# A change to a kernel

A Trainium2 kernel in Tile. Each change is traced through the code before it is run; then its result is given, and at the end why.

## The inputs

From the reference program:

~~~python
D_MODEL = 1024
BATCH = 1
SEQ = 2048
DEPTH = 1
DEC_BATCH = 1
DEC_SEQ = 512
PAST_LEN = 128
N_META = 16
GRID_W = 64
NA_HEADS = 8
NA_HEAD_DIM = 64
NA_WIDTH = NA_HEADS * NA_HEAD_DIM
NA_WIN_ROWS = 8
NA_WIN_COLS = 16
WA_Q_HEADS = 8
WA_KV_HEADS = 2
WA_HEAD_DIM = 64
WA_WIDTH = WA_Q_HEADS * WA_HEAD_DIM
WA_KV_WIDTH = WA_KV_HEADS * WA_HEAD_DIM
WINDOW = 128
BLOCK = 128
T5_BUCKETS = 32
T5_MAX_DIST = 128
RMS_EPS = 1e-6
NEG_INF = -1e30
IN_SIZES = (NA_WIDTH, NA_WIDTH, NA_WIDTH, NA_WIDTH,
            WA_WIDTH, WA_KV_WIDTH, WA_KV_WIDTH, WA_WIDTH,
            D_MODEL, D_MODEL)
IN_WIDTH = sum(IN_SIZES)
kernel_name = 'hybrid_na_window_gqa_encoder'
_drawn_inputs = setup_inputs
def setup_inputs(seed: int = 0) -> dict:
    key = jax.random.key(seed)
    ks = jax.random.split(key, 12)
    nrm = jax.random.normal
    return {
        'x_prompt': nrm(ks[0], (BATCH, SEQ, D_MODEL), jnp.float32),
        'x_sample': nrm(ks[1], (DEC_BATCH, DEC_SEQ, D_MODEL), jnp.float32),
        'meta_tokens': nrm(ks[2], (N_META, D_MODEL), jnp.float32),
        'norm_g': 1.0 + 0.05 * nrm(ks[3], (DEPTH, D_MODEL), jnp.float32),
        'w_in': nrm(ks[4], (DEPTH, D_MODEL, IN_WIDTH), jnp.float32) * D_MODEL ** -0.5,
        'na_rpb': 0.5 * nrm(ks[5], (DEPTH, NA_HEADS, 2 * NA_WIN_ROWS - 1, 2 * NA_WIN_COLS - 1), jnp.float32),
        'sink_logit': nrm(ks[6], (DEPTH, WA_Q_HEADS), jnp.float32),
        'w_proj_a': nrm(ks[7], (DEPTH, NA_WIDTH, D_MODEL), jnp.float32) * NA_WIDTH ** -0.5,
        'w_proj_b': nrm(ks[8], (DEPTH, WA_WIDTH, D_MODEL), jnp.float32) * WA_WIDTH ** -0.5,
        'w_out': nrm(ks[9], (DEPTH, D_MODEL, D_MODEL), jnp.float32) * D_MODEL ** -0.5,
        't5_bias': 0.5 * nrm(ks[10], (T5_BUCKETS, WA_Q_HEADS), jnp.float32),
        'final_g': 1.0 + 0.05 * nrm(ks[11], (D_MODEL,), jnp.float32),
    }
def setup_inputs(seed=0):
    import zlib
    import numpy as np
    out = dict(_drawn_inputs(seed))
    spreads = {}
    factors = {'meta_tokens': 3.479, 'norm_g': 8.0, 'na_rpb': 2.69, 'sink_logit': 8.0, 't5_bias': 3.852}
    for name, (base, spread) in spreads.items():
        noise = np.random.default_rng([zlib.crc32(name.encode()), seed]).standard_normal(out[name].shape)
        drawn = base * np.exp(spread * noise) if base else spread * noise
        out[name] = __import__('jax').numpy.asarray(drawn.astype(out[name].dtype))
    for name, factor in factors.items():
        out[name] = (out[name] * factor).astype(out[name].dtype)
    return out
~~~

## The kernel

This version passes the check below. Parts that the changes do not touch are left out, as marked.

~~~python
from contextlib import ExitStack, nullcontext
from itertools import chain, islice
import concourse.bass as bass
import concourse.tile as tile
from concourse import mybir
from concourse.masks import make_identity
from concourse._compat import with_exitstack
F32 = mybir.dt.float32
F32R = mybir.dt.float32r
I32 = mybir.dt.int32
AF = mybir.ActivationFunctionType
ALU = mybir.AluOpType
PSUM = bass.MemoryType.PSUM
DRAM = bass.MemoryType.DRAM
P = 128
D_MODEL = 1024
KT = D_MODEL // P
N_META = 16
GRID_W = 64
# ... lines 20 to 22 left out
WTOK = 512
# ... lines 24 to 26 left out
CG = ((0, 24), (8, 32), (24, 32), (40, 24))
META_COLS = (8, 24, 40)
# ... lines 29 to 66 left out
def encoder_block(ctx: ExitStack, tc: tile.TileContext, xT, x_end, w_in, w_pa, w_pb, w_o, norm_g, final_g,
# ... lines 68 to 70 left out
    dram = ctx.enter_context(tc.tile_pool(name="dram", bufs=1, space=DRAM))
# ... lines 72 to 74 left out
    qb_d = {(w, p): dt(f"qb{w}{p}", [P, 2, WTOK]) for w in range(NWIN) for p in range(4)}
    ka_d = [dt(f"ka{p}", [P, 2, TOK]) for p in range(4)]
    kam_d = [dt(f"kam{p}", [P, 2, GRID_W]) for p in range(4)]
    kb_d = dt("kb", [P, 2, 2, TOK])
    kbm_d = dt("kbm", [P, 2, 2, EXTRA])
    va_d = [dt(f"va{p}", [2, TOK // GRID_W * 8, 8, P]) for p in range(4)]
    va0_d = [dt(f"va0{p}", [2, P, 6, P]) for p in range(4)]
    vrow_d = [dt(f"vrow{p}", [8, 8, 2, P]) for p in range(4)]
    vb_d = dt("vb", [TOK, 2, P])
    vbm_d = dt("vbm", [N_META, 2, P])
    z_d = {(b, w, p): dt(f"z{b}{w}{p}", [P, WTOK]) for b in "ab" for w in range(NWIN) for p in range(4)}
    pre_d = dt("pre", [P, 4, 7, WTOK])
    wo_d = [dt(f"wo{c}", [P, 2, KT, WTOK]) for c in range(2)]
    g_d = {(b, w, f): dt(f"g{b}{w}{f}", [P, WTOK]) for b in "ab" for w in range(NWIN) for f in range(KT)}
# ... lines 89 to 95 stand in the diff
    ng = const.tile([P, KT], F32, name="ng")
    nc.scalar.dma_start(ng, norm_g)
    fg = const.tile([P, KT], F32, name="fg")
    nc.scalar.dma_start(fg, final_g)
    def f32(ap):
        return ap.bitcast(F32)
    last_move = [None]
    def move(out, in_):
        last_move[0] = nc.sync.dma_start(*(f32(a) if a.dtype == F32R else a for a in (out, in_)))
        return last_move[0]
    def mm3(ps, wh, wl, uh, ul, first, last):
        nc.tensor.matmul(ps, wh, uh, start=first, stop=False)
        nc.tensor.matmul(ps, wh, ul, start=False, stop=False)
        nc.tensor.matmul(ps, wl, uh, start=False, stop=last)
    def rsqrt(small, sq, m, nc_):
        ve, hv, r, t = (small.tile([P, 8], F32, tag=f"rs{i}", name=f"rs{i}")[:m, :nc_] for i in range(4))
        nc.vector.tensor_scalar(ve, sq, 1.0 / D_MODEL, EPS, ALU.mult, ALU.add)
        nc.vector.tensor_scalar(r.bitcast(I32), ve.bitcast(I32), 1, None, ALU.arith_shift_right)
        nc.vector.tensor_scalar(r.bitcast(I32), r.bitcast(I32), -1.0, float(0x5F3759DF), ALU.mult, ALU.add)
        nc.vector.tensor_scalar(hv, ve, -0.5, None, ALU.mult)
        for _ in range(3):
            if nc_ == 1:
                nc.vector.scalar_tensor_tensor(t, r, hv, r, ALU.mult, ALU.mult)
            else:
                nc.vector.tensor_mul(t, r, hv)
# ... lines 121 to 132 stand in the diff
                             ident[:m, None, :m].broadcast_to([m, nc_, m]),
                             r[:m, :, None].broadcast_to([m, nc_, m]))
    def spread(psum, tag, dg, m, nc_):
# ... lines 136 to 141 stand in the diff
    def fetch_w(src):
        raw = wpool.tile([P, KT * P], F32, tag="wraw", name="wraw")
        if len(src.shape) == 3:
            move(raw.rearrange("p (a f) -> p a f", a=2), src.rearrange("a p f -> p a f"))
        else:
            move(raw, src)
        return raw
    def split_part(h, l, r, eng=None):
        nc.scalar.copy(h, r)
        low[0] = (eng or lo_eng[0]).tensor_sub(l, r, f32(h)).ins
    def split_w(raw, engines=()):
        wt = wpool.tile([P, 2, KT * P], F32R, tag="wt", name="wt")
        for i, c in enumerate(range(0, KT * P, 4 * P)):
            split_part(wt[:, 0, c : c + 4 * P], wt[:, 1, c : c + 4 * P], raw[:, c : c + 4 * P], *engines[i : i + 1])
        return wt
    class Weights:
        def __init__(self, srcs):
# ... lines 159 to 161 left out
            self.split(0)
# ... lines 163 to 165 left out
        def split(self, i):
            if i < len(self.srcs):
                self.wt[i] = split_w(self.raw.pop(i))
        def next(self):
# ... lines 170 to 172 left out
            self.split(i + 1)
            return self.wt.pop(i)
    last = ExitStack()
    uxp = last.enter_context(tc.tile_pool(name="uxp", bufs=1, side="right"))
    ev = last.enter_context(tc.tile_pool(name="ev", bufs=4, side="right"))
    UW = WTOK + N_META
    PITCH = WTOK + GRID_W
    def split(out_h, out_l, src, scale=None):
        if scale is None:
            nc.scalar.copy(out_h, src)
            nc.vector.tensor_sub(out_l, src, f32(out_h))
        else:
            nc.scalar.mul(out_h, src, scale)
            nc.vector.scalar_tensor_tensor(out_l, src, scale, f32(out_h), ALU.mult, ALU.subtract)
    def project(wt, u, c0, n, pool, tag):
        ps = pool.tile([P, WTOK], F32, tag=tag, name="mm")
        for k in range(KT):
            s = slice(k * P, (k + 1) * P)
            mm3(ps[:, :n], wt[:, 0, s], wt[:, 1, s], u[0][:, k, c0 : c0 + n], u[1][:, k, c0 : c0 + n],
                k == 0, k == KT - 1)
# ... lines 193 to 200 left out
    def combine(dst, ps, other):
        if other is None:
            nc.scalar.copy(dst, ps)
        else:
            mark[0] = other[0](dst, ps, other[1]).ins
    def put_act(dst, func, ps, other):
        t = ev.tile([P, 2, WTOK], F32, tag="ev", name="eva")[:, 0, :]
# ... lines 208 to 211 left out
        if func == AF.Tanh:
            nc.scalar.activation(t, src, func, scale=0.5)
            nc.vector.tensor_scalar(t, t, 0.5, 0.5, ALU.mult, ALU.add)
# ... lines 215 to 220 left out
        for ps in project(wt, u, 0, WTOK, pool, tag):
# ... lines 222 to 225 left out
    up = sb.enter_context(tc.tile_pool(name="up", bufs=1))
    st = sb.enter_context(tc.tile_pool(name="st", bufs=2))
    ph.enter_context(tc.manual_schedule(engines={mybir.EngineType.PE, mybir.EngineType.SP}))
    ps_mm = ph.enter_context(tc.tile_pool(name="ps_mm", bufs=5, space=PSUM))
    ps_t = ph.enter_context(tc.tile_pool(name="ps_t", bufs=3, space=PSUM))
    def operand(i, shape, name):
        return (up if i < 5 else uxp).tile(shape, F32R, tag=f"u{i}", name=name)
    def prep_last(meta):
        w = NWIN - 1
        uh, ul = (operand(i, [P, KT, PITCH], f"u4{i}") for i in (5, 6))
        us[w] = (uh, ul, us[w][2] if w in us else uxp.tile([P, UW + N_META], F32, tag="rs4", name="rs4")[:, :UW])
        rs = us[w][2]
        for k in range(0, KT, 2):
            rows = xT[k * P : (k + 2) * P]
            xt = ev.tile([P, 2, WTOK], F32, tag="ev", name="xt")
            move(xt, rows[:, w * WTOK : (w + 1) * WTOK].rearrange("(k p) t -> p k t", p=P))
            if meta and k == 0:
                xm = st.tile([P, KT, N_META], F32, tag="xm", name="xm", bufs=1)
                move(xm, xT[:, TOK:].rearrange("(k p) t -> p k t", p=P))
            for j in range(2):
# ... lines 246 to 248 left out
                nc.vector.scalar_tensor_tensor(ul[:, k + j, :WTOK], xt[:, j, :], g, f32(h), ALU.mult, ALU.subtract)
            if meta:
                nc.scalar.activation(xt, xt, AF.Square)
                if k == 0:
                    nc.vector.tensor_add(rs[:, :WTOK], xt[:, 0, :], xt[:, 1, :])
                else:
                    for j in range(2):
                        nc.vector.tensor_add(rs[:, :WTOK], rs[:, :WTOK], xt[:, j, :])
        if not meta:
            return
        t = ev.tile([P, WTOK], F32, tag="t", name="xms", bufs=3)
        a, b = (t[:, i * P : (i + 1) * P].rearrange("p (k m) -> p k m", m=N_META) for i in range(2))
        nc.vector.tensor_mul(a, xm, ng[:, :, None].broadcast_to([P, KT, N_META]))
        mh, ml = uh[:, :, WTOK:UW], ul[:, :, WTOK:UW]
        nc.scalar.copy(mh, a)
        nc.vector.tensor_sub(ml, a, f32(mh))
        nc.scalar.activation(b, xm, AF.Square)
        for n in (4, 2):
            nc.vector.tensor_add(b[:, :n], b[:, :n], b[:, n : 2 * n])
        nc.vector.tensor_add(rs[:, WTOK:], b[:, 0], b[:, 1])
        yield
        sq = st.tile([P, 32], F32, tag="sq", name="sq", bufs=1)[:, :5]
        nc.vector.memset(sq, 1.0)
        v = ps_t.tile([P, WTOK], F32, tag="vt", name="fin_v")
        for c in range(4):
            nc.tensor.matmul(v[:, c : c + 1], rs[:, c * P : (c + 1) * P], ones[:, 0:1], start=True, stop=True)
        nc.tensor.matmul(v[:N_META, 4:5], rs[:, WTOK:], ones[:, 0:1], start=True, stop=True)
        nc.scalar.copy(sq[:, :4], v[:, :4])
        nc.scalar.copy(sq[:N_META, 4:5], v[:N_META, 4:5])
        r = rsqrt(uxp, sq, P, 5)
        dgs = [ev.tile([P, WTOK], F32, tag="t", name="rs_dg", bufs=3) for _ in range(2)]
        diagonal(dgs[0], r[:, :4], P)
        diagonal(dgs[1], r[:N_META, 4:5], N_META)
        yield
        for dg, c0, m, nc_ in (dgs[0], 0, P, 4), (dgs[1], WTOK, N_META, 1):
            nc.scalar.copy(rs[:, c0 : c0 + nc_ * m], spread(ps_t, "vt", dg, m, nc_)[:, : nc_ * m])
        yield
    b11, b12, b21, b22 = range(4)
    def scale(x, kk, j, rss):
        g = ng[:, kk + 4 * (j // 2) : kk + 4 * (j // 2) + 1]
        nc.vector.scalar_tensor_tensor(x, x, g, rss[j % 2], ALU.mult, ALU.mult)
    def part(ops, i, kk, src):
        h = ops[i][:, 0, kk, :]
        nc.scalar.copy(h, src)
# ... lines 293 to 303 left out
    def prep_first(sp, wa, loaded):
        sub = nc.vector.tensor_sub
        tts = sp.tile([P, 2, WTOK], F32, tag="tt", name="tt")
        rss = [sp.tile([P, WTOK], F32, tag=f"rs{i}", name=f"rsp{i}") for i in range(2)]
        xs = [st.tile([P, 4, WTOK], F32, tag="x0", name="x0", bufs=1)]
# ... lines 309 to 318 left out
        for i, eng in ((1, nc.gpsimd), (0, nc.vector)):
            for j in (i, 2 + i):
                for kk in (0, 2):
                    sq = ev.tile([P, 2, WTOK], F32, tag="ev", name="sq")
                    nc.scalar.activation(sq, xs[j][:, kk : kk + 2], AF.Square)
                    if j == i and kk == 0:
                        eng.tensor_add(rss[i], sq[:, 0, :], sq[:, 1, :])
                    else:
                        for y in range(2):
                            eng.tensor_add(rss[i], rss[i], sq[:, y, :])
        yield
        v = ps_t.tile([P, WTOK], F32, tag="vt", name="fin_v")
        for i in range(2):
            for c in range(4):
                nc.tensor.matmul(v[:, 4 * i + c : 4 * i + c + 1], rss[i][:, c * P : (c + 1) * P], ones[:, 0:1],
                                 start=True, stop=True)
        r = rsqrt(uxp, v[:, :8], P, 8)
        dgs = [ev.tile([P, WTOK], F32, tag="t", name="rs_dg", bufs=3) for _ in range(2)]
        for i in range(2):
            diagonal(dgs[i], r[:, 4 * i : 4 * i + 4], P)
        yield
        for i in range(2):
            nc.scalar.copy(rss[i], spread(ps_t, "vt", dgs[i], P, 4))
        yield
        ops = operands(wa)
        for kk in range(4):
            x = [t[:, kk] for t in xs]
            t1, t3, t2, t4 = x[b12], tts[:, 0, :], tts[:, 1, :], x[b21]
            with after_mark():
                scale(x[b12], kk, b12, rss)
                scale(x[b22], kk, b22, rss)
                sub(t3, x[b22], x[b12])
            yield
            with after_mark():
                scale(x[b11], kk, b11, rss)
# ... lines 354 to 356 left out
            yield
            with after_mark():
                sub(t2, x[b22], t1)
                part(ops, 3, kk, t1)
                scale(x[b21], kk, b21, rss)
            yield
            with after_mark():
                part(ops, 2, kk, t2)
                part(ops, 1, kk, x[b21])
                sub(t4, x[b21], t2)
            yield
# ... lines 368 to 397 stand in the diff
                move(x0[:, 2 * half : 2 * half + 2],
# ... lines 399 to 409 stand in the diff
                scale(x[j], kk, j, rss)
            nc.vector.tensor_sub(tt[:, 0], x[b22], x[b12])
            nc.vector.tensor_sub(x[b12], x[b12], x[b11])
            nc.vector.tensor_sub(tt[:, 1], x[b22], x[b12])
            t4 = ev.tile([P, 2, WTOK], F32, tag="ev", name="t4")[:, 0]
            nc.vector.tensor_sub(t4, x[b21], tt[:, 1])
            yield
            move(pre_d[:, kk, 0:4], x0)
            move(pre_d[:, kk, 4:6], tt)
            move(pre_d[:, kk, 6], t4)
            yield
    def prep_end():
        t = st.tile([P, 4, WTOK], F32R, tag="x0", name="wos", bufs=1)
        for c in range(2):
            for k in range(KT):
# ... lines 425 to 432 left out
    def prep_second(sp, wa):
        ts = []
        def load(kk):
# ... lines 436 to 438 left out
            ts.append(t)
# ... lines 440 to 442 left out
        x3 = st.tile([P, 4, WTOK], F32, tag="x0", name="x0", bufs=1)
        yield
        ops = operands(wa)
        for kk in range(4):
            for i, j in (4, 3), (0, 0), (3, 1), (2, 4), (1, 2):
                with after_mark():
                    part(ops, i, kk, ts[kk][:, j])
# ... lines 450 to 460 left out
    def later(steps, fn, *args):
        queue.append([steps, fn, args])
    def tick():
# ... lines 464 to 467 left out
        for _, fn, args in due:
            fn(*args)
    def put_q(br, w, p, ps, other):
        src = ps
        if other is not None:
            src = ev.tile([P, WTOK], F32, tag="t", name="tq", bufs=3)
            combine(src, ps, other)
        e = ev.tile([P, 2, WTOK], F32R, tag="ev", name="evq")
# ... lines 476 to 480 left out
        split(hi, lo, src)
# ... lines 482 to 485 left out
    def put_k(br, w, p, src):
        e = ev.tile([P, 2, WTOK], F32R, tag="ev", name="evk")
        split(e[:, 0, :], e[:, 1, :], src, 0.125)
        ws = slice(w * WTOK, (w + 1) * WTOK)
# ... lines 490 to 494 left out
    km = st.tile([P, 2, GRID_W], F32R, tag="km", name="km", bufs=1)
    def put_k_meta(br, p, src):
        c0, n = (META_COLS[0], len(META_COLS)) if br == "a" else (0, 1)
        if p == 0:
            nc.vector.memset(f32(km), 0.0)
        hi, lo = (km[:, i, c0 : c0 + n * N_META].rearrange("p (n m) -> p n m", m=N_META) for i in range(2))
        split(hi, lo, src[:, None, :].broadcast_to([P, n, N_META]), 0.125)
# ... lines 502 to 506 left out
    def transposed(dst, src, nch, n):
        tp = ps_t.tile([P, WTOK], F32, tag="vt", name="vt")
        for c in range(nch):
            nc.tensor.transpose(tp[:n, c * P : (c + 1) * P], src[:, c * P : c * P + n], ident)
        tv = tp[:n, : nch * P].rearrange("p (c g f) -> p c g f", g=2, f=64)
        dv = dst[:n, :, :nch].rearrange("p g c (h f) -> p c g h f", h=2)
        split(dv[:, :, :, 0, :], dv[:, :, :, 1, :], tv)
    def put_v_blocks(br, w, p, t):
        e = ev.tile([P, 2, WTOK], F32R, tag="ev", name="evv").rearrange("p i t -> p (i t)")
        ev4 = e.rearrange("p (b i f) -> p b i f", i=2, f=32)
        h, l = ev4[:, :, 0], ev4[:, :, 1]
        for x in range(2) if br == "a" else ():
            c = slice(x * 256, (x + 1) * 256)
# ... lines 520 to 522 left out
        nc.scalar.copy(h, f32(l))
# ... lines 524 to 526 left out
    def store_v_blocks(br, w, p, e, q):
        rows, g, f0 = slice(32 * q, 32 * q + 32), q // 2, q % 2 * 32
        for x in range(2):
# ... lines 530 to 533 left out
            else:
                c0 = 64 * x + f0
# ... lines 536 to 539 left out
        vn = ev.tile([P, 2, 4, P], F32R, tag="ev", name="vn")
# ... lines 541 to 617 left out
    def alone(f, wt, held):
        w = NWIN - 1
        u = us[w]
        rs = u[2]
# ... lines 622 to 632 left out
        for c0, n in (0, 256), (256, 272):
# ... lines 634 to 675 left out
        yield dict(x1=x1, p6=x2[:, :, lo], p5=x2[:, :, hi], p7=x3,
                   p4=x4[:, :, lo], p3=x4[:, :, hi])
    def sides_first(raws, x1):
        ss = [t[:, i] for t in (ev.tile([P, 2, WTOK], F32, tag="ev", name="s") for _ in range(2)) for i in range(2)]
        steps = sides(raws, x1, ss, nc.vector, None)
# ... lines 681 to 686 left out
        for kk in range(4):
# ... lines 688 to 692 left out
    def bank(name):
        return ps_mm.tile([P, WTOK], F32, tag="mm", name=name)
# ... lines 695 to 707 left out
    def pairs(pp, wa, wb, fs, a, x, raw1, ahead, at, opening):
        u = us[wa]
        add = nc.vector.tensor_add
        tail = None
        def close(f1, f2, x, a, e, u2):
# ... lines 713 to 715 left out
            store(f1, wb, e, (add, u2))
        def step(j, place):
            if (j, place) in at:
                next(ahead)
        lag[0] = 2
        raws = [fetch_pair(pp, fs[1], raw1)]
        for j, (f1, f2) in enumerate(fs):
            end = j + 1 == len(fs)
            step(j, 0)
            pool = ev if end else pp[1]
# ... lines 726 to 729 left out
            if j + 2 < len(fs):
                raws.append(fetch_pair(pp, fs[j + 2]))
# ... lines 732 to 734 left out
            if end:
                opening()
                g, b = bank("pg"), bank("pb")
# ... lines 738 to 740 left out
            e = bank("pe")
            product(e, x["p5"], u[3], True)
            if not end:
                with tc.issue_after(copied[0]):
                    nxt = sides_next(pp, raws.pop(0))
# ... lines 746 to 748 left out
            if not end:
                store(f2, wb, e, (add, u3))
                tail = (f1, f2, x, a, e, u2)
                x = nxt
        def last_sum():
            add(u2, e, u2)
            store(f1, wb, b, (add, u2))
        return (lambda: store(f2, wb, e, (add, u3)), lambda: store(f2, wa, g, (add, u3)), last_sum)
    def beside(fs, raws, wts, own, wa, steps, at):
        held = [own, None if own is None else []]
# ... lines 759 to 761 left out
        at = list(at)
        q = 0
        for i, f in enumerate(fs):
            if i:
                wts.append(split_w(raws[i + 1]))
                if i + 3 < len(ws):
                    raws.append(fetch_w(w_in[ws[i + 3]]))
            for _ in alone(f, wts[i], held):
# ... lines 770 to 776 left out
                while at and at[0] <= q:
                    at.pop(0)
                    next(steps)
                tick()
        for r in steps:
# ... lines 782 to 785 left out
        a = begin(both[0][0], wa, wts[-1], us[wa], ev)
        with tc.issue_after(copied[0]):
            for _ in steps:
# ... lines 789 to 795 left out
    def start_w(fs):
# ... lines 797 to 799 left out
        raws.append(fetch_w(w_in[fs[1]]))
        raws.append(fetch_w(w_in[fs[2]]))
        yield
        wts.append(split_w(raws[1]))
        raws.append(fetch_w(w_in[fs[3]]))
        yield
    def pass_(wa, a, first, raw1, ahead, extra, opening):
        with ExitStack() as pp:
            pool = [pp.enter_context(tc.tile_pool(name=f"p{i}", bufs=1, reuse_waits="tile")) for i in range(3)]
            return pairs(pool, wa, wa + 1, both, a, first.send(pool[2]), raw1, ahead, extra, opening)
    w0 = start_w(firsts)
    raws, wts = next(w0)
    own = prep_last(True)
    next(own)
    with tc.tile_pool(name="sp", bufs=1, reuse_waits="tile") as sp:
        loaded = []
        steps = prep_first(sp, 0, loaded)
        next(w0)
        next(steps)
        next(w0)
        loaded.append(last_move[0])
# ... lines 821 to 827 stand in the diff
    raws, wts = opened
    next(w0)
    with tc.tile_pool(name="sp", bufs=1, reuse_waits="tile") as sp:
        steps = prep_second(sp, 2)
        next(steps)
        for fn in finals:
            fn()
        next(w0)
        begun = beside(rest, raws, wts, None, 2, steps, range(1, 25, 3))
    srcs = [w_in[f] for f in range(GA, 42)]
    for w in range(NWIN):
        srcs += [x[f : f + 2] for x in (w_pa, w_pb) for f in range(0, KT, 2)]
        if w < NWIN - 1:
            srcs += [w_o[f] for f in range(KT)]
# ... lines 842 to 846 left out
    finals = pass_(2, *begun, prep_end(), [(j + (i != 1), i) for j in range(2 * KT) for i in (1, 0, 2)], open_weights)
# ... lines 848 to 850 left out
    def scores_max(s, n, bias):
        nm = at.tile([P, 1], F32, tag="nm", name="nm", bufs=8)
        nc.vector.tensor_tensor_reduce(s[:, :n], s[:, :n], bias, -1.0, 3.0e38, ALU.add, ALU.min, nm)
        return nm
    def sums_of():
        return at.tile([P, 2], F32, tag="sm", name="sm", bufs=8)
    def exps(out, s, nm, sm):
        nc.scalar.activation(out, s, AF.Exp, bias=nm, scale=-1.0, accum_out=sm)
# ... lines 859 to 862 left out
    def normalise(out, pr, rd, on_act=False):
        if on_act:
            nc.scalar.mul(out, pr, rd)
        else:
            nc.vector.tensor_scalar(out, pr, rd, None, ALU.mult)
    def y_split(br, w, p, y32, eng=nc.gpsimd):
# ... lines 869 to 871 left out
        nc.scalar.copy(yh[:, p, :], y32)
        eng.tensor_sub(yl[:, p, :], y32, f32(yh[:, p, :]))
    turn = [0]
    def unit_a(w, p, h, g, sh):
# ... lines 876 to 880 left out
        c0, C = CG[g]
        n = R * C
        nb, kb = C // 8, R * 8
        hs = slice(64 * h, 64 * h + 64)
        qs = slice(g * P, (g + 1) * P)
        if g == 0 and h == 0:
            q = sh["q"] = ld.tile([P, 2, 2, WTOK], F32R, tag="q", name="q")
            move(q.rearrange("p h i t -> p h (i t)"), qa_d[w, p].rearrange("(h d) j x -> (d j) h x", h=2))
        if g == 0 and h == 1:
            z = sh["z"] = ld.tile([P, WTOK], F32, tag="z", name="z")
            move(z, z_d["a", w, p])
        if g == 0:
            kd = sh["kd"] = ld.tile([P, R, GRID_W], F32R, tag="kd", name="kd")
            move(kd[:, 1:, :].rearrange("p r c -> p (r c)"),
                 ka_d[p][hs].rearrange("d i t -> (d i) t")[:, t0 : t0 + nt])
            move(kd[:, 0, :], kam_d[p][hs].rearrange("d i t -> (d i) t"))
            v = sh["v"] = ld.tile([P, 8, P], F32R, tag="v", name="v", bufs=3)
# ... lines 898 to 903 left out
            b = sh["b"] = ld.tile([P, a_kind_width(2)], F32, tag="ba", name="ba")
            move(b[:, : a_kind_width(kind)], bias_a[kind][2 * p + h])
        q, kd, v, z, bias = (sh.get(x) for x in ("q", "kd", "v", "z", "b"))
        yield
        if g == 0 and h == 0:
            sh["y"] = at.tile([P, WTOK], F32, tag="y32", name="y32")
        y32 = sh["y"]
# ... lines 911 to 914 left out
        nc.tensor.matmul(sv, q[:, h, 0, qs], kd[:, :, c0 : c0 + C], start=True, stop=False)
        nc.tensor.matmul(sv, q[:, h, 1, qs], kd[:, :, c0 : c0 + C], start=False, stop=True)
# ... lines 917 to 923 left out
        if w == 0:
# ... lines 925 to 928 left out
            m0 = META_COLS[(0, 0, 1, 2)[g]] - c0
# ... lines 930 to 940 left out
        for i, (x, _) in enumerate(blocks):
# ... lines 942 to 947 left out
        if g == 1:
            sh["o"] = ps_o.tile([P, WTOK], F32, tag="o", name="oa")
# ... lines 950 to 969 left out
    def unit_b(w, gh, n, i, sh):
# ... lines 971 to 973 left out
        gs = slice(64 * gh, 64 * gh + 64)
# ... lines 975 to 977 left out
        qs = slice(n * P, (n + 1) * P)
        if n == 0 and i == 0:
            v = sh["v"] = ld.tile([P, (thi - tlo) // P, P], F32R, tag="v", name="vb", bufs=3)
            move(v, vb_d[tlo:thi, gh, :].rearrange("(b p) f -> p b f", p=P))
        if n == 0 and i == 0:
            q = sh["q"] = ld.tile([P, 2, 2, WTOK], F32R, tag="q", name="q")
            for j in range(2):
                move(q[:, j], qb_d[w, p + j].rearrange("(h d) i t -> (d i) h t", h=2))
            bt = sh["b"] = ld.tile([P, 2, 2, EXTRA + 3 * P + N_META], F32, tag="ba", name="bb")
# ... lines 987 to 989 left out
        if n == 0 and first:
            bt0 = sh["b0", i] = ld.tile([P, 2, EXTRA + 2 * P + N_META], F32, tag="b0", name="bb0")
            move(bt0[:, :, : EXTRA + 2 * P], bias_b0[p])
            move(bt0[:, 0, EXTRA + 2 * P :], bias_b0[p][:, 0, :N_META])
        if n == 2:
            z = sh["z", i] = ld.tile([P, WTOK], F32, tag="z", name="z")
            move(z, z_d["b", w, p])
        if i == 0:
            kt = sh["k"] = ld.tile([P, 2, EXTRA + 3 * P + N_META], F32R, tag="kd", name="kbt")
# ... lines 999 to 1002 left out
        kt, q, z = sh["k"], sh["q"][:, i], sh.get(("z", i))
        yield
        if n == 0:
            sh["y", i] = at.tile([P, WTOK], F32, tag="y32", name="y32")
        y32 = sh["y", i]
        bt = sh["b0", i] if first else sh["b"][:, i]
        prs = at.tile([P, 2 * HALF], F32, tag="pr", name="prs", bufs=3)
        cols = slice(HALF - ncol, HALF), slice(HALF, HALF + ncol)
# ... lines 1011 to 1014 left out
        for h in range(2):
# ... lines 1016 to 1018 left out
            ks = slice(N_META * (1 - h), N_META * (1 - h) + ncol)
            nc.tensor.matmul(s[:, :ncol], q[:, h, qs], kt[:, 0, ks], start=True, stop=False)
            nc.tensor.matmul(s[:, :ncol], q[:, h, qs], kt[:, 1, ks], start=False, stop=True)
            nm = scores_max(s, ncol, bt[:, h, ks])
# ... lines 1023 to 1028 left out
        slots = [("k", j) for j in range(nbk)] + [("m", 0)]
        parts = []
        c0 = 6 * ((2 * n + i) % 2)
        for half in range(0, len(slots), 2):
            tp = ps_p.tile([P, WTOK], F32, tag="tp", name="tp")
            part = slots[half : half + 2]
            nk = sum(1 for t, _ in part if t == "k")
            for m, (t, j) in enumerate(part):
                c = 2 * m * P
                if t == "k":
                    for h in range(2):
                        nc.tensor.transpose(tp[:, c + h * P : c + (h + 1) * P],
                                            prs[:, k0[h] + j * P : k0[h] + (j + 1) * P], ident)
                else:
                    nc.tensor.transpose(tp[: 2 * N_META, c : c + P], prs[:, HALF - N_META : HALF + N_META], ident)
            if nk:
                x = slice(c0 + 2 * half, c0 + 2 * half + 2 * nk)
                tb = tp[:, : nk * 2 * P].rearrange("p (b t) -> p b t", t=P)
                nc.scalar.copy(ph_[:, x], tb)
                nc.vector.tensor_sub(pl_[:, x], tb, f32(ph_[:, x]))
            for m, (t, j) in enumerate(part):
                c = slice(2 * m * P, 2 * (m + 1) * P)
                if t == "k":
                    x = slice(c0 + 2 * (half + m), c0 + 2 * (half + m) + 2)
                    parts.append((j, *(t[:, x].rearrange("p b t -> p (b t)") for t in (ph_, pl_))))
                else:
                    pm = pms[(2 * n + i) % 2]
                    tm = tp[:32, c.start : c.start + P]
                    nc.scalar.copy(pm[0:32], tm)
                    nc.vector.tensor_sub(pm[32:64], tm, f32(pm[0:32]))
                    nc.scalar.copy(pm[64:96], f32(pm[0:32]))
        yield
        o = ps_o.tile([P, WTOK], F32, tag="o", name="ob")
        for m, (j, hi, lo) in enumerate(parts):
            vb = sh["v"][:, (b0 - tlo) // P + j, :]
# ... lines 1064 to 1070 left out
        nc.scalar.copy(ol, o[64:128, : 2 * P])
        for h in range(2):
            hs = slice(64 * h, 64 * h + 64)
            nc.vector.tensor_add(y32[hs, qs], o[:64, h * P : (h + 1) * P], ol[:, h * P : (h + 1) * P])
        if n == 3:
            eng = nc.vector if w == NWIN - 1 and gh else nc.gpsimd
            eng.tensor_mul(y32, y32, z)
            y_split("b", w, p, y32, eng)
        yield
    pools = {}
    def last_gates():
        w = NWIN - 1
        for f in range(GA, 42):
            wt = weights.next()
# ... lines 1085 to 1092 stand in the diff
        move(t, src)
        return t
    def dense_pa(w):
        yh, yl = ys["a", w]
        for f in range(KT):
            if f % 2 == 0:
                wt = weights.next()
            sg = gated("sga", g_d["a", w, f])
            ps = ps_d.tile([P, WTOK], F32, tag="d", name="psa")
            for k in range(4):
                s = slice((4 * (f % 2) + k) * P, (4 * (f % 2) + k + 1) * P)
                mm3(ps, wt[:, 0, s], wt[:, 1, s], yh[:, k, :], yl[:, k, :], k == 0, k == 3)
                if k % 2:
                    yield
            ta = acc["t", w, f] = pools["m"].tile([P, WTOK], F32, tag=f"mh{f}", name="ta")
            nc.vector.tensor_mul(ta, ps, sg)
    def dense_pb(w):
        yh, yl = ys["b", w]
        acc["m", w] = []
        for f in range(KT):
            if f % 2 == 0:
                wt = weights.next()
            sg = gated("sgb", g_d["b", w, f])
            ps = ps_d.tile([P, WTOK], F32, tag="d", name="psb")
            for k in range(4):
                s = slice((4 * (f % 2) + k) * P, (4 * (f % 2) + k + 1) * P)
                mm3(ps, wt[:, 0, s], wt[:, 1, s], yh[:, k, :], yl[:, k, :], k == 0, k == 3)
                if k % 2:
                    yield
            nc.vector.tensor_mul(sg, ps, sg)
            nc.gpsimd.tensor_add(sg, sg, acc["t", w, f])
            mh, ml = (pools["m"].tile([P, WTOK], F32R, tag=f"m{i}{f}", name=f"m{i}") for i in "hl")
            acc["m", w].append((mh, ml))
            nc.scalar.copy(mh, sg)
# ... lines 1127 to 1134 stand in the diff
            ps = ps_d.tile([P, WTOK], F32, tag="d", name="pso")
            for k in range(KT):
                s = slice(k * P, (k + 1) * P)
                mm3(ps, wt[:, 0, s], wt[:, 1, s], *acc["m", w][k], k == 0, k == KT - 1)
                if k % 2:
                    yield
            hT = acc["h", w, f] = pools["m"].tile([P, WTOK], F32, tag="hT", name="hT", bufs=8)
            nc.vector.tensor_add(hT, ps, x)
            nc.scalar.activation(x, hT, AF.Square)
            nc.scalar.mul(hT, hT, fg[:, f : f + 1])
            if f == 0:
                nc.gpsimd.tensor_copy(ssq, x)
# ... lines 1147 to 1158 stand in the diff
            hT = acc["h", w, f]
            with tc.issue_after(low[0]):
                nc.gpsimd.tensor_mul(hT, hT, rbs)
            dst = outT_s if w == 0 else outT_p
            c0 = 0 if w == 0 else (w - 1) * WTOK
            move(dst[f * P : (f + 1) * P, c0 : c0 + WTOK], hT)
            yield
    def finish_end():
        w = NWIN - 1
        tl = ctx.enter_context(tc.tile_pool(name="tl", bufs=1, reuse_waits="tile"))
        halves = [[tl.tile([P, KT, WTOK], F32R, tag=f"wo{i}{c}", name=f"wo{i}") for i in "hl"] for c in range(2)]
        wo = [(c, i, slice(k, k + 4)) for c in range(2) for k in (0, 4) for i in range(2)]
        fr = tl.tile([P, D_MODEL], F32, tag="fr", name="fr")
        hs = [tl.tile([P, D_MODEL], F32, tag=f"h{b}", name="h") for b in range(4)]
        small = pools["d"].tile([P, WTOK], F32, tag="rbs", name="sqe", bufs=1)
        banks = [0]
        def bank(name):
            pool, tag = (ps_d, "d") if banks[0] % 4 > 1 else (ps_s, "s")
            banks[0] += 1
            return pool.tile([P, WTOK], F32, tag=tag, name=name)
        def load(n):
            for _ in range(n):
                c, i, ks = wo.pop(0)
                move(halves[c][i][:, ks], wo_d[c][:, i, ks])
        yh, yl = ys["b", w]
        ms = []
        for f0 in range(0, KT, 2):
            wt = weights.next()
            pss, sgs = [bank("psb") for _ in range(2)], []
            for k0 in (0, 2):
                for i, ps in enumerate(pss):
                    f = f0 + i
                    if k0 == 0:
                        sgs.append((pools["d"].tile([P, WTOK], F32, tag="sg", name="sgb", bufs=3) if f < 3 else
                                    tl.tile([P, WTOK], F32, tag="sg", name="sgb", bufs=3)))
                        move(sgs[i], g_d["b", w, f])
                    for k in (k0, k0 + 1):
                        s = slice((4 * i + k) * P, (4 * i + k + 1) * P)
                        mm3(ps, wt[:, 0, s], wt[:, 1, s], yh[:, k, :], yl[:, k, :], k == 0, k == 3)
                    if k0:
                        sg = sgs[i]
                        nc.vector.tensor_mul(sg, ps, sg)
                        nc.vector.tensor_add(sg, sg, acc["t", w, f])
                        mh, ml = (pools["m"].tile([P, WTOK], F32R, tag=f"m{x}{f}", name=f"m{x}") for x in "hl")
                        ms.append((mh, ml))
                        nc.scalar.copy(mh, sg)
                        nc.vector.tensor_sub(ml, sg, f32(mh))
                load(1)
# ... lines 1207 to 1220 stand in the diff
        for c in range(2):
# ... lines 1222 to 1238 stand in the diff
                move(out_e[ts, cs], h[:, cs])
    def with_fill(main, fill):
        for _ in main:
            yield
            next(fill, None)
        for _ in fill:
            yield
    def phases(w, br):
        if br == "a":
            if w == 0:
                yield from islice(gates, GATES_A)
            else:
                yield from dense_pb(w - 1)
                yield from dense_out(w - 1, range(0, 4))
        elif w == 0:
            yield from gates
            open_dense()
            yield from dense_pa(0)
# ... lines 1257 to 1263 stand in the diff
    gates = last_gates()
    COUNT = {("a", 0): GATES_A, ("b", 0): 80 - GATES_0 - GATES_A - HELD, ("b", NWIN - 1): 30}
    units = []
    for w in range(NWIN):
        for p in range(4):
            sh = {}
            units += [("a", w, unit_a(w, p, h, g, sh), 1) for h in range(2) for g in range(4)]
        for gh in range(2):
            sh = {}
            units += [("b", w, unit_b(w, gh, n, i, sh), 2) for n in range(4) for i in range(2)]
    yp = ctx.enter_context(tc.tile_pool(name="yp", bufs=1, reuse_waits="tile"))
    attn = ExitStack()
    ld = attn.enter_context(tc.tile_pool(name="ld", bufs=2, reuse_waits="tile"))
    at = attn.enter_context(tc.tile_pool(name="at", bufs=2, reuse_waits="tile"))
# ... lines 1278 to 1284 left out
    ps_s = ctx.enter_context(tc.tile_pool(name="ps_s", bufs=2, space=PSUM))
    ps_p = ctx.enter_context(tc.tile_pool(name="ps_p", bufs=3, space=PSUM))
    ps_o = ctx.enter_context(tc.tile_pool(name="ps_o", bufs=1, space=PSUM))
    ps_d = ctx.enter_context(tc.tile_pool(name="ps_d", bufs=2, space=PSUM))
# ... lines 1289 to 1292 left out
    with tc.manual_schedule(engines={E.PE}):
# ... lines 1294 to 1302 left out
        for _ in islice(gates, GATES_0 - 4):
# ... lines 1304 to 1306 left out
        for _ in islice(gates, 4):
# ... lines 1308 to 1313 left out
        for i in range(N):
            br, w, _, weight = units[i]
# ... lines 1316 to 1335 left out
        for _ in dense:
# ... lines 1337 to 1343 left out
def _layout(x_prompt, x_sample, meta_tokens, norm_g, w_in, na_rpb, sink_logit, w_proj_a, w_proj_b, w_out,
# ... lines 1345 to 1357 left out
    out["norm_g"] = a["norm_g"][0].reshape(KT, P).T
    out["final_g"] = a["final_g"].reshape(KT, P).T
# ... lines 1360 to 1363 left out
    for kind, w in enumerate((0, 1, 2, 4)):
        rows, i0, k0, kr = a_window(w)
        i = i0 + d
        rs = np.clip(i - 4, 0, rows - 8)
        krow = k0 + np.arange(kr)
        row_ok = (krow[None] >= rs[:, None]) & (krow[None] < rs[:, None] + 8)
        ri = np.clip(krow[None] - i[:, None] + 7, 0, 14)
        pieces = []
        for g in (0, 1, 3):
            c0, C = CG[g]
            j = 16 * g + j16
            cs = np.clip(j - 8, 0, GRID_W - 16)
            kc = c0 + np.arange(C)
# ... lines 1377 to 1394 left out
    kk = np.arange(3 * P)
# ... lines 1396 to 1406 left out
def kernel(**inputs):
# ... lines 1408 to 1415 left out
    for name in _INS:
        a = laid[name]
        arrays[f"in_{name}_dram"] = a
        args.append(nc.dram_tensor(f"in_{name}_dram", a.shape, _mybir.dt.from_np(a.dtype), kind="ExternalInput").ap())
    for i, (shape, dtype) in enumerate(_OUTS):
        t = _mybir.dt.from_np(_np.dtype(dtype))
        args.append(nc.dram_tensor(f"out_{i}_dram", shape, t, kind="ExternalOutput").ap())
# ... lines 1423 to 1427 left out
~~~

## The check

Each version is built for the chip and then run in the instruction-level simulator with its race detector on. The run must end, and the outputs must be finite and agree with the reference within bounds. A version can fail by a data race, a semaphore race, a deadlock, NaN or inf, wrong values, a read of memory that it has not written, or a refusal by the build. The simulator fills memory that was never written with NaN and refuses most reads of bytes that still belong to an earlier tile. Tile gives a tile its slot at its first write; tiles of one tag take their slots in the order in which the code first writes them, while other ready work may be reordered; a deadlock over slots is found when the kernel is built.

## Change 1, to the kernel above

~~~diff
--- before.py
+++ after.py
@@ -89,7 +89,8 @@
     const = ctx.enter_context(tc.tile_pool(name="const", bufs=1))
     ident = const.tile([P, P], F32, name="ident")
     make_identity(nc, ident)
-    ones = const.tile([P, P], F32, name="ones")
+    ones_r = const.tile([P, P], F32R, name="ones")
+    ones = ones_r.bitcast(F32)
     nc.vector.memset(ones, 1.0)
     warm = const.tile([P, 1], F32, name="warm")
     nc.scalar.activation(warm, ones[:, 0:1], AF.Silu)
@@ -121,12 +122,6 @@
                 nc.vector.tensor_mul(t, t, r)
             nc.vector.scalar_tensor_tensor(r, t, 1.5, r, ALU.add, ALU.mult)
         return r
-    def sums(ssq, c0, m, nc_, psum, tag):
-        v = psum.tile([P, WTOK], F32, tag=tag, name="fin_v")
-        for c in range(nc_):
-            nc.tensor.matmul(v[:m, c : c + 1], ssq[:, c0 + c * m : c0 + (c + 1) * m], ones[:, 0:1],
-                             start=True, stop=True)
-        return v[:m, :nc_]
     def diagonal(dg, r, m):
         nc_ = r.shape[1]
         nc.vector.tensor_mul(dg[:m, : nc_ * m].rearrange("p (c n) -> p c n", n=m),
@@ -136,6 +131,26 @@
         rb = psum.tile([P, WTOK], F32, tag=tag, name="rs_rb")
         for c in range(nc_):
             nc.tensor.matmul(rb[:, c * P : c * P + m], ones[:m, :], dg[:m, c * m : c * m + m], start=True, stop=True)
+        return rb
+    def sums_parts(small, h, l, psum, tag):
+        v = psum.tile([P, WTOK], F32, tag=tag, name="fin_v")
+        nc.tensor.matmul(v, ones_r, h, start=True, stop=False)
+        nc.tensor.matmul(v, ones_r, l, start=False, stop=True)
+        sq = small.tile([P, 8], F32, tag="rs4", name="rs4")[:, :4]
+        for c in range(4):
+            piece = v[:, c * P : (c + 1) * P]
+            nc.vector.tensor_tensor_reduce(piece, piece, ident, 1.0, 0.0, ALU.mult, ALU.add, sq[:, c : c + 1])
+        return sq
+    def diagonal_parts(small, dh, dl, r):
+        rh, rl = (small.tile([P, 8], F32R, tag=f"rs{i}", name=f"rs{i}")[:, :4] for i in (5, 6))
+        nc.scalar.copy(rh, r)
+        nc.vector.tensor_sub(rl, r, f32(rh))
+        diagonal(dh, f32(rh), P)
+        diagonal(dl, f32(rl), P)
+    def spread_parts(psum, tag, dh, dl):
+        rb = psum.tile([P, WTOK], F32, tag=tag, name="rs_rb")
+        nc.tensor.matmul(rb, ones_r, dh, start=True, stop=False)
+        nc.tensor.matmul(rb, ones_r, dl, start=False, stop=True)
         return rb
     wpool = ctx.enter_context(tc.tile_pool(name="wpool", bufs=2))
     lo_eng, low = [nc.vector], [None]
@@ -368,30 +383,33 @@
         yield "last"
         last_operands(ops, ((5, xs[b21]), (6, xs[b22])))
     def prep_ahead(w):
-        x0 = st.tile([P, 4, WTOK], F32, tag="x0", name="xa", bufs=1)
-        x = x0[:, 2:4]
+        x0 = st.tile([P, 4, WTOK], F32R, tag="x0", name="xa", bufs=1)
+        x = f32(x0[:, 2:4])
+        parts = []
         for n in range(KT):
             k, i = n // 2 * 2, n % 2
             move(x, xT[k * P : (k + 2) * P, (w + i) * WTOK : (w + i + 1) * WTOK].rearrange("(k p) t -> p k t", p=P))
             yield
-            acc = x0[:, i]
+            acc = f32(x0[:, i])
             nc.scalar.activation(x, x, AF.Square)
             if n < 2:
                 nc.gpsimd.tensor_add(acc, x[:, 0, :], x[:, 1, :])
             else:
                 for j in range(2):
                     nc.gpsimd.tensor_add(acc, acc, x[:, j, :])
-            yield
-        v = ps_t.tile([P, WTOK], F32, tag="vt", name="fin_v")
+            if n >= KT - 2:
+                e = ev.tile([P, 2, WTOK], F32R, tag="ev", name="xq")
+                split(e[:, 0, :], e[:, 1, :], acc)
+                parts.append((e[:, 0, :], e[:, 1, :]))
+            yield
         for i in range(2):
-            for c in range(4):
-                nc.tensor.matmul(v[:, 4 * i + c : 4 * i + c + 1], x0[:, i, c * P : (c + 1) * P], ones[:, 0:1],
-                                 start=True, stop=True)
-        r = rsqrt(uxp, v[:, :8], P, 8)
-        dgs = [ev.tile([P, WTOK], F32, tag="t", name="rs_dg", bufs=3) for _ in range(2)]
+            r = rsqrt(uxp, sums_parts(uxp, *parts[i], ps_t, "vt"), P, 4)
+            diagonal_parts(uxp, x0[:, i], x0[:, 2 + i], r)
+        yield
+        rss = []
         for i in range(2):
-            diagonal(dgs[i], r[:, 4 * i : 4 * i + 4], P)
-        yield
+            rss.append(ev.tile([P, WTOK], F32, tag="t", name=f"rsa{i}", bufs=3))
+            nc.scalar.copy(rss[i], spread_parts(ps_t, "vt", x0[:, i], x0[:, 2 + i]))
         for kk in range(4):
             x0 = st.tile([P, 4, WTOK], F32, tag="x0", name="xa", bufs=1)
             for half in range(2):
@@ -399,11 +417,6 @@
                      xT[(kk + 4 * half) * P : (kk + 4 * half + 1) * P, w * WTOK : (w + 2) * WTOK]
                      .rearrange("p (i t) -> p i t", t=WTOK))
             yield
-            if kk == 0:
-                rss = []
-                for i in range(2):
-                    rss.append(ev.tile([P, WTOK], F32, tag="t", name=f"rsa{i}", bufs=3))
-                    nc.scalar.copy(rss[i], spread(ps_t, "vt", dgs[i], P, 4))
             x = [x0[:, j] for j in range(4)]
             tt = ev.tile([P, 2, WTOK], F32, tag="ev", name="tt")
             for j in range(4):
@@ -821,7 +834,7 @@
         next(steps)
         zero_rows()
         begun = beside(firsts, raws, wts, (own, (9, 14)), 0, steps, [2, 20, 27, *(28 + 27 * i // 10 for i in range(16))])
-    steps = [(0, 1), *((n, i) for n in range(1, KT) for i in (0, 1)), (KT, 0), (9, 0), (9, 1),
+    steps = [(0, 1), *((n, i) for n in range(1, KT) for i in (0, 1)), (KT, 0), (KT, 2), (9, 1),
              *((j, i) for j in range(10, 18) for i in ((0, 2) if j % 2 == 0 else (1,)))]
     w0, opened = start_w(rest), []
     finals = pass_(0, *begun, prep_ahead(2), dict(zip(steps[:-1], steps[:-1])), lambda: opened.extend(next(w0)))
@@ -1085,8 +1098,8 @@
             yield from gate(w, f, wt, us[w], ps_d, "d")
     def open_dense():
         last.close()
-        pools["m"] = ctx.enter_context(tc.tile_pool(name="mp", bufs=1, side="right", reuse_waits="tile"))
-        pools["d"] = ctx.enter_context(tc.tile_pool(name="dn", bufs=2, side="right", reuse_waits="tile"))
+        for i, name, bufs in ("d", "dn", 2), ("m", "mp", 1):
+            pools[i] = ctx.enter_context(tc.tile_pool(name=name, bufs=bufs, side="right", reuse_waits="tile"))
     acc = {}
     def gated(name, src):
         t = pools["d"].tile([P, WTOK], F32, tag="sg", name=name, bufs=3)
@@ -1127,8 +1140,8 @@
             nc.gpsimd.tensor_sub(ml, sg, f32(mh))
     def dense_out(w, fs):
         if fs[0] == 0:
-            acc["s", w] = pools["d"].tile([P, WTOK], F32, tag="ssq", name="ssq", bufs=1)
-        ssq = acc["s", w]
+            acc["s", w] = pools["d"].tile([P, WTOK], F32R, tag="ssq", name="ssq", bufs=1)
+        ssq = f32(acc["s", w])
         for f in fs:
             wt = weights.next()
             x = gated("xres", xT[f * P : (f + 1) * P, w * WTOK : (w + 1) * WTOK])
@@ -1147,12 +1160,17 @@
             else:
                 nc.gpsimd.tensor_add(ssq, ssq, x)
     def dense_fin(w):
-        r = rsqrt(pools["d"], sums(acc["s", w], 0, P, 4, ps_d, "d"), P, 4)
-        dg = pools["d"].tile([P, WTOK], F32, tag="rbs", name="rs_dg", bufs=1)
-        diagonal(dg, r, P)
+        small, sl = pools["d"], acc["s", w]
+        sh = small.tile([P, WTOK], F32R, tag="rbs", name="ssh", bufs=1)
+        nc.scalar.copy(sh, f32(sl))
+        nc.vector.tensor_sub(sl, f32(sl), f32(sh))
+        yield
+        r = rsqrt(small, sums_parts(small, sh, sl, ps_d, "d"), P, 4)
+        dg = small.tile([P, WTOK], F32R, tag="rbs", name="rs_dg", bufs=1)
+        diagonal_parts(small, dg, sl, r)
         for _ in range(5):
             yield
-        rb = spread(ps_d, "d", dg, P, 4)
+        rb = spread_parts(ps_d, "d", dg, sl)
         rbs = pools["d"].tile([P, WTOK], F32, tag="rbs", name="rbs", bufs=1)
         nc.scalar.copy(rbs, rb)
         for f in range(KT):
@@ -1207,14 +1225,17 @@
         move(fr, final_row)
         for b in range(4):
             move(hs[b], x_end[b * P : (b + 1) * P])
-        def out(ps, b, c, ks):
+        def out(ps, b, c, ks, x=slice(0, WTOK)):
             wh, wl = halves[c]
             ts = slice(b * P, (b + 1) * P)
             for k in ks:
                 mh, ml = ms[k]
-                nc.tensor.matmul(ps, mh[:, ts], wh[:, k, :], start=k == 0, stop=False)
-                nc.tensor.matmul(ps, mh[:, ts], wl[:, k, :], start=False, stop=False)
-                nc.tensor.matmul(ps, ml[:, ts], wh[:, k, :], start=False, stop=k == KT - 1)
+                nc.tensor.matmul(ps, mh[:, ts], wh[:, k, x], start=k == 0, stop=False)
+                nc.tensor.matmul(ps, mh[:, ts], wl[:, k, x], start=False, stop=False)
+                nc.tensor.matmul(ps, ml[:, ts], wh[:, k, x], start=False, stop=k == KT - 1)
+        def residual(ps, h, sq):
+            nc.vector.tensor_add(h, h, ps)
+            nc.scalar.activation(ps, h, AF.Square, accum_out=sq)
         begun = [bank("pse") for _ in range(2)]
         for b in range(2):
             out(begun[b], b, 0, range(KT - 2))
@@ -1222,17 +1243,26 @@
             cs = slice(c * WTOK, (c + 1) * WTOK)
             for b in range(4):
                 ts = slice(b * P, (b + 1) * P)
-                h, sq = hs[b], small[:, 4 * b : 4 * b + 3]
+                h, sq = hs[b], small[:, 4 * b : 4 * b + 4]
                 ahead = bool(begun)
-                ps = begun.pop(0) if ahead else bank("pse")
-                out(ps, b, c, range(KT - 2 if ahead else 0, KT))
-                nc.vector.tensor_add(h[:, cs], h[:, cs], ps)
-                nc.scalar.activation(ps, h[:, cs], AF.Square, accum_out=sq[:, c : c + 1])
+                if (b, c) == (3, 1):
+                    for i in range(2):
+                        x = slice(i * 2 * P, (i + 1) * 2 * P)
+                        ps = bank("pse")[:, : 2 * P]
+                        out(ps, b, c, range(KT), x)
+                        residual(ps, h[:, WTOK + x.start : WTOK + x.stop], sq[:, 1 + 2 * i : 2 + 2 * i])
+                        if i == 0:
+                            nc.vector.tensor_add(sq[:, 0:1], sq[:, 0:1], sq[:, 1:2])
+                    sq = sq[:, 0:4:3]
+                else:
+                    ps = begun.pop(0) if ahead else bank("pse")
+                    out(ps, b, c, range(KT - 2 if ahead else 0, KT))
+                    residual(ps, h[:, cs], sq[:, c : c + 1])
                 if c == 0:
                     nc.vector.tensor_mul(h[:, cs], h[:, cs], fr[:, cs])
                     continue
-                nc.vector.tensor_add(sq[:, 2:3], sq[:, 0:1], sq[:, 1:2])
-                r = rsqrt(pools["d"], sq[:, 2:3], P, 1)
+                nc.vector.tensor_add(sq[:, 0:1], sq[:, 0:1], sq[:, 1:2])
+                r = rsqrt(pools["d"], sq[:, 0:1], P, 1)
                 nc.scalar.mul(h[:, :WTOK], h[:, :WTOK], r)
                 move(out_e[ts, :WTOK], h[:, :WTOK])
                 nc.vector.scalar_tensor_tensor(h[:, cs], h[:, cs], r, fr[:, cs], ALU.mult, ALU.mult)
@@ -1257,7 +1287,7 @@
         else:
             yield from dense_out(w - 1, range(4, 8))
             pa = dense_pa(w)
-            yield from islice(pa, 3)
+            yield from islice(pa, 2)
             yield from with_fill(pa, dense_fin(w - 1))
     GATES_0, GATES_A, HELD = 8, 40, 5
     LAST = 4
~~~

### Trace

1. The diff, hunk by hunk.
 - `ones_r`: the const tile becomes F32R, and `ones` is its F32 view.
 - `sums` goes. `sums_parts`, `diagonal_parts` and `spread_parts` arrive. They touch one PSUM bank each, small tags `rs4`, `rs5`, `rs6`, and `ident`.
 - `prep_ahead`: `x0` becomes F32R, the accumulators are split into two `ev` tiles, and the pool passed as `small` is `uxp`. The diagonals go into `x0`.
 - The step list: `(9, 0)` becomes `(KT, 2)`.
 - `open_dense`: pool order is swapped.
 - `dense_out` and `dense_fin`: `ssq` is F32R; `sh`, `dg`, `rbs` share tag `rbs`.
 - `finish_end`: the last product is cut into two halves of 256 columns, with `sq` four wide.
 - `phases`: `islice(pa, 3)` becomes 2.

2. Is `ones` written before use under its new name? `nc.vector.memset(ones, 1.0)` writes through the F32 view of the same tile, and `ones_r` reads those bytes. 1.0 is a value any reduced format holds. This closes.

3. Does `sums_parts` compute the sums? `matmul(v, ones_r, h, start=True, stop=False)` then `l` with `start=False, stop=True` gives, on every partition, the sum over partitions of h + l, 512 columns, one 2 KiB bank. Then `tensor_tensor_reduce(piece, piece, ident, 1.0, 0.0, ALU.mult, ALU.add, sq[:, c : c + 1])` multiplies by the identity and adds along the free axis. Partition p gets column c*128+p. The argument order matches `scores_max`, where -1.0 is the scale and 3.0e38 the start of a min. One input is PSUM, the other SBUF, and the output is 4-byte, as the Trainium skill's PSUM page asks. The values are right.

4. Does `diagonal_parts` fit its operands? `dh` is `[P, WTOK]`, `r` is `[P, 4]`, so `diagonal` writes 4*128 = 512 columns. `spread_parts` multiplies by all-ones, so column c*128+n receives r[n, c] from the high part plus the low part. Both parts are complete before the matmuls that read them, through tracked tile dependencies. It closes.

5. `prep_ahead` buffers. At n = 6, i = 0 and at n = 7, i = 1, `acc` is final and is split to an `ev` tile. `x0[:, 2 + i]` held `x`, whose last reads are the gpsimd adds. `diagonal_parts(uxp, x0[:, i], x0[:, 2 + i], r)` overwrites `acc` after the split and `x` after the adds. The dependencies are per tile and Tile orders them. Yields: 16 in the n loop, one after the diagonals, and two per kk, making 25, as before. The step list swaps one entry for another, so its length also stays.

6. Which slots do the new small tiles take in `uxp`? `sums_parts` has `small.tile([P, 8], F32, tag="rs4", name="rs4")`, and `prep_ahead` passes `uxp`. The pool is `tc.tile_pool(name="uxp", bufs=1, side="right")`. `prep_last` has `uxp.tile([P, UW + N_META], F32, tag="rs4", name="rs4")[:, :UW]`. The tag is the same and the pool is the same, with one slot. Sizes differ (544 against 8 floats), which only sizes the slot to the larger.

7. Is the earlier `rs4` tile finished when `prep_ahead(2)` writes the later one? It is written first by `prep_last(True)`, whose first `next(own)` comes before `beside(firsts, ...)`. It is stored in `us[4][2]`. `prep_last` itself says `us[w][2] if w in us else uxp.tile(...)`, so a second call keeps that tile and allocates no other. `alone` takes `u = us[w]` and `rs = u[2]`, with w = NWIN - 1 = 4. `alone` is called by `beside(firsts, ...)` and again by `beside(rest, raws, wts, None, 2, ...)`. `last_gates` later hands `us[w]` to `gate`. The lines in `alone` that use `rs` are left out, but the name is fetched there to scale that window's products, and its per-token factors stand nowhere else printed.

8. Order in the code: `finals = pass_(0, *begun, prep_ahead(2), ...)` stands between the two `beside` calls. In it, the first `sums_parts` writes `sq[:, 0:1]`, the first write of the new `rs4` tile, so the slot is asked for there. The single slot is free only after every accessor of the old tile, and those include the `alone` calls for `rest` that come afterwards.

9. Can those later readers run ahead of the new tile's write? They scale products made on PE. PE is under `manual_schedule`, so its order is the code's. In that order, `spread_parts` of `prep_ahead` stands before the products of `alone(rest)`. `spread_parts` needs `dh`, which needs `rh`, `r`, `rsqrt`, and so `sq` of `rs4`. The cycle: new `rs4` waits for the release of old `rs4`; the release waits for the `rest` readers; these wait for PE products behind `spread_parts`; `spread_parts` waits for new `rs4`. Also, `prep_second` reads `pre_d`, which `prep_ahead` fills after `rss`. No reordering of Vector or Scalar work cuts the cycle.

10. Is a second use inside `prep_ahead` a further problem? The loop over i takes `rs4` twice; the first ends at its `rsqrt` reads, so the two alone would follow each other. `rs5` and `rs6` appear under no other printed `uxp` tag; `operand` uses `u5` and `u6`, which are other names. Those close.

11. `dense_fin` uses `pools["d"]`, where no other printed tile has tag `rs4`. Tag `rbs`, one slot: `sh` is last read by the `h` matmul of `sums_parts`; `dg` is written after `rsqrt`; `rbs` is written from `rb`, after the matmul that read `dg`. Each is a chain in program order. `sl` is overwritten by the low diagonal after the `l` matmul. Closed.

12. `finish_end`, at (b, c) = (3, 1): halves x = 0:256 and 256:512, `h` columns 512:768 and 768:1024. The accumulators are sq[:, 1:2] then sq[:, 3:4]. Column 0 takes column 1 before the second half; `sq[:, 0:4:3]` is columns 0 and 3, and their sum is the full row. b = 3 reaches `small` column 15. `begun` is empty there. Each half has its own bank with its own start. The arithmetic holds.

13. Weighing: the arithmetic of the new sums, diagonals and halves holds. The tag `rs4` in one-slot `uxp` makes a new tile wait for a tile whose readers depend on it, on every schedule. That is met when slots are assigned during the build, before any value is computed. The reservation is only that the reads in `alone` and `gate` stand in left-out lines. The forecast is a slot deadlock.

Verdict before the run: it deadlocks (chance of passing: 5 in 100).

### Result

The version deadlocked.

~~~text
DeadlockException: Deadlock detected!
Tile rs4_3043 (needed by I-3044, InstCustomDveAnt from kernel.py::142) is waiting for a slot of tag 'rs4' (without tag= or offset=, a tile's tag is its name) of pool 'uxp' (bufs=1); all of that tag's slots are held by rs4_293.
Tile s3_3252 (needed by I-3270, InstTensorTensor from kernel.py::686) is waiting for a slot of tag 's' of pool 'p0' (bufs=3); all of that tag's slots are held by s0_3249, s1_3250, s2_3251.
Tile xa_3215 (needed by I-3216, InstDMACopy from kernel.py::105) is waiting for a slot of tag 'x0' of pool 'st' (bufs=1); all of that tag's slots are held by xa_1702.
If the tiles on a line above must be live at the same time, raise bufs= for their tag or give some of them another tag.
  line 1453, in kernel: with _tile.TileContext(nc, schedule_with_timeline_sim=True) as tc:
~~~

## Trying a fix

Steps 6 to 9 found it: `rs4_3043` is the `sq` of `sums_parts`, and `rs4_293` is `prep_last`'s long-lived tile in one-slot `uxp`. `s3_3252` and `xa_3215` queue behind them. `sq` needs another tag; `rs3` is free until `rsqrt` has read `sq`.

~~~diff
--- before.py
+++ after.py
@@ -137,5 +137,5 @@
         nc.tensor.matmul(v, ones_r, h, start=True, stop=False)
         nc.tensor.matmul(v, ones_r, l, start=False, stop=True)
-        sq = small.tile([P, 8], F32, tag="rs4", name="rs4")[:, :4]
+        sq = small.tile([P, 8], F32, tag="rs3", name="sq")[:, :4]
         for c in range(4):
             piece = v[:, c * P : (c + 1) * P]
~~~

`sq` now shares `rs3` with `t` of `rsqrt`. Its last reader writes `ve`, and `t` is first written from values that come from `ve`, so the handover has no cycle, in `uxp` or in `dn`. Shape and dtype match, so no space is added. The remaining risk is a second fault hidden behind the deadlock: the two `xq` tiles hold two of four `ev` slots, and other lines also use that tag. That risk seems modest. Chance of passing: 86 in 100.

The patched version was refused by the build.

~~~text
DOES NOT COMPILE: [INTERNAL_ERROR] [NCC_INLA001] Unhandled exception with message: === BIR verification failed ===
Reason: Instruction output is consumed by FP32r matmult I-3207 but is not rounded to FP32r
Instruction: I-1703
Opcode: DMACopy
Instruction Source: (DMACopy: I-1703)Source Kernel "kernel:"File "kernel.py",line 105
Output index: 0
Argument AP:
Access Pattern: [[2048,128],[512,2],[1,512]]
Offset: 1024
Memory Location: {xa_1702}@SB<0,125152>(128x8192)#Internal DebugInfo: <xa_1702||[128, 4, 512]>
[cut]
~~~

### A second try, on top of the first

The slot deadlock is gone; a refusal it hid now shows, and the message is cut. DMACopy I-1703 writes `xa_1702` at offset 1024, which is 2 * 512: planes 2 and 3 of `x0`, loaded as F32 from `xT`. FP32r matmult I-3207, likely one of `spread_parts`, reads that tile. The diagonals overwrite those planes first, yet the verifier still counts the unrounded writer of the same tile. The change set this off by making `x0` F32R and writing it through `f32`. Diagonals need a tile with rounding writers only; a new `x0`-tag tile costs no space. `dense_fin` has the same slip: `ssq` gets F32 sums through a view, then `sl` feeds FP32r matmuls. Its low part needs its own tile, live beside `ssq` and `sh`, so tag `sg`; the low diagonal can follow in tag `ssq`.

~~~diff
--- before.py
+++ after.py
@@ -384,6 +384,6 @@
         last_operands(ops, ((5, xs[b21]), (6, xs[b22])))
     def prep_ahead(w):
-        x0 = st.tile([P, 4, WTOK], F32R, tag="x0", name="xa", bufs=1)
-        x = f32(x0[:, 2:4])
+        x0 = st.tile([P, 4, WTOK], F32, tag="x0", name="xa", bufs=1)
+        x = x0[:, 2:4]
         parts = []
         for n in range(KT):
@@ -391,5 +391,5 @@
             move(x, xT[k * P : (k + 2) * P, (w + i) * WTOK : (w + i + 1) * WTOK].rearrange("(k p) t -> p k t", p=P))
             yield
-            acc = f32(x0[:, i])
+            acc = x0[:, i]
             nc.scalar.activation(x, x, AF.Square)
             if n < 2:
@@ -403,12 +403,13 @@
                 parts.append((e[:, 0, :], e[:, 1, :]))
             yield
+        xd = st.tile([P, 4, WTOK], F32R, tag="x0", name="xd", bufs=1)
         for i in range(2):
             r = rsqrt(uxp, sums_parts(uxp, *parts[i], ps_t, "vt"), P, 4)
-            diagonal_parts(uxp, x0[:, i], x0[:, 2 + i], r)
+            diagonal_parts(uxp, xd[:, i], xd[:, 2 + i], r)
         yield
         rss = []
         for i in range(2):
             rss.append(ev.tile([P, WTOK], F32, tag="t", name=f"rsa{i}", bufs=3))
-            nc.scalar.copy(rss[i], spread_parts(ps_t, "vt", x0[:, i], x0[:, 2 + i]))
+            nc.scalar.copy(rss[i], spread_parts(ps_t, "vt", xd[:, i], xd[:, 2 + i]))
         for kk in range(4):
             x0 = st.tile([P, 4, WTOK], F32, tag="x0", name="xa", bufs=1)
@@ -1141,6 +1142,6 @@
     def dense_out(w, fs):
         if fs[0] == 0:
-            acc["s", w] = pools["d"].tile([P, WTOK], F32R, tag="ssq", name="ssq", bufs=1)
-        ssq = f32(acc["s", w])
+            acc["s", w] = pools["d"].tile([P, WTOK], F32, tag="ssq", name="ssq", bufs=1)
+        ssq = acc["s", w]
         for f in fs:
             wt = weights.next()
@@ -1161,15 +1162,17 @@
                 nc.gpsimd.tensor_add(ssq, ssq, x)
     def dense_fin(w):
-        small, sl = pools["d"], acc["s", w]
+        small, ssq = pools["d"], acc["s", w]
         sh = small.tile([P, WTOK], F32R, tag="rbs", name="ssh", bufs=1)
-        nc.scalar.copy(sh, f32(sl))
-        nc.vector.tensor_sub(sl, f32(sl), f32(sh))
+        nc.scalar.copy(sh, ssq)
+        sl = small.tile([P, WTOK], F32R, tag="sg", name="ssl", bufs=3)
+        nc.vector.tensor_sub(sl, ssq, f32(sh))
         yield
         r = rsqrt(small, sums_parts(small, sh, sl, ps_d, "d"), P, 4)
         dg = small.tile([P, WTOK], F32R, tag="rbs", name="rs_dg", bufs=1)
-        diagonal_parts(small, dg, sl, r)
+        dl = small.tile([P, WTOK], F32R, tag="ssq", name="dl", bufs=1)
+        diagonal_parts(small, dg, dl, r)
         for _ in range(5):
             yield
-        rb = spread_parts(ps_d, "d", dg, sl)
+        rb = spread_parts(ps_d, "d", dg, dl)
         rbs = pools["d"].tile([P, WTOK], F32, tag="rbs", name="rbs", bufs=1)
         nc.scalar.copy(rbs, rb)
~~~

Every FP32r operand of the new sums and spreads now lies in a tile written only at F32R, apart from `ones_r`, whose `memset` goes through an F32 view and was not the writer named. No space is added. `xd` waits only for splits and adds before it, `dl` only for the two reads of `ssq`, and the `sg` slot is held until the low matmul. The risks are the memset being refused next and the cut or left-out parts. Chance of passing: 77 in 100.

The patched version passed the check.

The patched version passed the simulator check and was not run on a chip. It cures both faults and keeps the FP32r products. For the rounding it changes no value that a product reads: the diagonals already overwrote the loads at F32R, and `sl` was already rewritten at F32R, so the second try meets the verifier's rule and does not mend a wrong value. In exchange `xd` waits for `x0`'s release, and the low part holds one `sg` slot. `t` waits for the read of `sq`, which its values, coming from `ve`, already put before it. The `dense_fin` edits were not tested alone. The build accepted the `memset` behind `ones_r`. Naming `spread_parts` for I-3207 was a likely reading only.

## Why change 1 failed

Slots: tiles of one tag in one pool share its slots, and where there is one slot a new tile waits for every use of the old one, later-coded ones included. The release of a tile depends on all its accessors, and slots are given at first write, in code order. Before the change `prep_ahead` passed `v[:, :8]` from PSUM to `rsqrt`, whose tags are `rs0` to `rs3`, so it asked for no `rs4`. The reads of `rs` by `alone` for `rest` stand in left-out lines, so that link of the cycle is only likely; the holder `rs4_293` is named by the message.

Rounding: the refusal gives the rule that output consumed by an FP32r matmult must be rounded to FP32r. Here it named the load into the tile, although the diagonals overwrite those planes before the products. Before the change `x0` and the `rs_dg` tiles were F32 and fed F32 products, so the rule did not apply to them. The patched version keeps the F32 loads and sums in F32 tiles and gives the diagonals F32R tiles of their own.

On a chip. The build stops while the instructions are being ordered, so no program exists and nothing reaches a chip.

The trace in hindsight. The forecast was right. Steps 6 to 9 decided it: same tag, same one-slot pool, and a holder with readers after the new tile's first write. The trace missed the second fault. Steps 5 and 11 weighed only the order of reads and writes in `x0` and `sl`, not whether their F32 writers may share a tile with FP32r operands; the first try's run showed this for `x0`, and for `sl` it was not tested alone. Two side remarks are false. Step 1 says that the three new helpers touch one PSUM bank each, but `diagonal_parts` touches none. Step 5 counts two yields per kk in `prep_ahead`; the code has three, so the count is 16 + 1 + 12 = 29, the same before and after the change, and the forecast does not rest on it. Steps 7 and 9 rested on left-out lines, for the reads of `rs` in `alone` and `gate` and for `prep_second` reading `pre_d`. The forms judged in steps 2, 3 and 12 stand unchanged in the patched version, which passed.

To carry over. When a change adds a small helper tile to a pool handed in as an argument, list every tag already used in that pool by every caller. A tag reused in a `bufs=1` pool, where the tag has one slot, must wait for the last use of the older tile, even one the code writes later. When a tile becomes an FP32r operand, list its writers too: plain F32 loads from a kernel input such as `xT`, and F32 sums, belong in a tile of their own.
